# A change to a kernel

A Trainium2 kernel in Tile. Each change is traced through the code before it is run; then its result is given, and at the end why.

## The inputs

From the reference program:

~~~python
D_MODEL = 1024
BATCH = 1
SEQ = 1024
DEPTH = 1
HEAD_DIM = 64
BLOCK = 128
RMS_EPS = 1e-6
SUBLN_EPS = 1e-5
A_HEADS = 4
A_QK = A_HEADS * 2 * HEAD_DIM
A_WIDTH = A_HEADS * 2 * HEAD_DIM
B_HEADS = 8
B_KV_HEADS = 2
B_GROUP = B_HEADS // B_KV_HEADS
B_WIDTH = B_HEADS * HEAD_DIM
B_KV = B_KV_HEADS * HEAD_DIM
WINDOW = 128
C_HEADS = 8
C_WIDTH = C_HEADS * HEAD_DIM
N_BRANCH = 3
SPLITS = (A_QK, A_QK, A_WIDTH, A_WIDTH,
          B_WIDTH, B_KV, B_KV, B_WIDTH,
          C_WIDTH, C_WIDTH, C_WIDTH, C_HEADS, C_WIDTH,
          N_BRANCH * D_MODEL)
D_IN = sum(SPLITS)
kernel_name = "hybrid_diff_swa_fox_gated_block"
_drawn_inputs = setup_inputs
def setup_inputs(seed: int = 0) -> dict:
    key = jax.random.key(seed)
    ks = jax.random.split(key, 16)
    f32 = jnp.float32
    nrm = lambda k, shape: jax.random.normal(k, shape, dtype=f32)
    return {
        "x": nrm(ks[0], (BATCH, SEQ, D_MODEL)),
        "norm_gain": 1.0 + 0.05 * nrm(ks[1], (DEPTH, D_MODEL)),
        "w_in": nrm(ks[2], (DEPTH, D_MODEL, D_IN)) * D_MODEL ** -0.5,
        "b_forget": 0.1 * nrm(ks[3], (DEPTH, C_HEADS)),
        "lambda_q1": 0.1 * nrm(ks[4], (DEPTH, HEAD_DIM)),
        "lambda_k1": 0.1 * nrm(ks[5], (DEPTH, HEAD_DIM)),
        "lambda_q2": 0.1 * nrm(ks[6], (DEPTH, HEAD_DIM)),
        "lambda_k2": 0.1 * nrm(ks[7], (DEPTH, HEAD_DIM)),
        "subln_gain": 1.0 + 0.05 * nrm(ks[8], (DEPTH, 2 * HEAD_DIM)),
        "sinks": 0.5 * nrm(ks[9], (DEPTH, B_HEADS)),
        "w_up_a": nrm(ks[10], (DEPTH, A_WIDTH, D_MODEL)) * A_WIDTH ** -0.5,
        "w_up_b": nrm(ks[11], (DEPTH, B_WIDTH, D_MODEL)) * B_WIDTH ** -0.5,
        "w_up_c": nrm(ks[12], (DEPTH, C_WIDTH, D_MODEL)) * C_WIDTH ** -0.5,
        "w_o": nrm(ks[13], (DEPTH, D_MODEL, D_MODEL)) * D_MODEL ** -0.5,
        "final_gain": 1.0 + 0.05 * nrm(ks[14], (D_MODEL,)),
    }
def setup_inputs(seed=0):
    import zlib
    import numpy as np
    out = dict(_drawn_inputs(seed))
    spreads = {}
    factors = {'b_forget': 5.764,
     'lambda_k1': 7.219,
     'lambda_q2': 7.594,
     'lambda_k2': 2.919,
     'subln_gain': 4.479,
     'sinks': 8.0}
    for name, (base, spread) in spreads.items():
        noise = np.random.default_rng([zlib.crc32(name.encode()), seed]).standard_normal(out[name].shape)
        drawn = base * np.exp(spread * noise) if base else spread * noise
        out[name] = __import__('jax').numpy.asarray(drawn.astype(out[name].dtype))
    for name, factor in factors.items():
        out[name] = (out[name] * factor).astype(out[name].dtype)
    return out
~~~

## The kernel

This version passes the check below. Parts that the changes do not touch are left out, as marked.

~~~python
import math
from contextlib import ExitStack
import concourse.bass as bass
import concourse.tile as tile
from concourse import mybir
from concourse.masks import make_identity
from concourse._compat import with_exitstack
F32 = mybir.dt.float32
F32R = mybir.dt.float32r
AF = mybir.ActivationFunctionType
ALU = mybir.AluOpType
PSUM = bass.MemoryType.PSUM
DRAM = bass.MemoryType.DRAM
P = 128
S = 1024
D = 1024
NK = D // P
NB = S // P
NEG = -1.0e30
RMS_EPS = 1e-6
QA, KA, VA, GA = 0, 512, 1024, 1536
QB, KB, VB, GB = 2048, 2560, 2688, 2816
QC, KC, VC, FC, GC = 3328, 3840, 4352, 4864, 4872
GM = 5384
SCALE = 0.125
SLOPES_A = [2.0 ** (-2 * (h + 1)) for h in range(4)]
SLOPES_B = [2.0 ** (-(h + 1)) for h in range(8)]
LAM_INIT = 0.8 - 0.6 * math.exp(0.0)
NST, NW, NSF = 5, 4, 4
NE, NF, NQK = 6, 3, 16
BP, BS, BT, BY = 2, 2, 2, 2
LAG, AHEAD, TVLAG = 2, 3, 1
NROW = 6
DIRECT = [(0, d) for d in range(8)] + [(2, d) for d in (6, 7, 4, 5, 2, 3, 0, 1)]
NLAST, GPART, NY, NSUM = 6, 2, 5, 8.0
GATE_AT = {"b": (0, 1, 2, 3, 4, 4, 5, 5), "c": (1, 1, 2, 2, 3, 4, 5, 5)}
FILL_END, FILL_Z = 8, 1.5
FILL_0, FILL_B, FILL_C, FILL_A = 28, 0.8, 0.6, 0.75
NPW, UPAHEAD, WARM = 3, 2, 14
UPS = [(br, d) for br in "bca" for d in range(NK)]
WO_AT = {5 + 2 * n: (m, t) for n, (m, t) in enumerate((m, t) for m in ((0, 0), 3, 2, (1, 0)) for t in range(2))}
WO_I = {(0, 0): 0, (1, 0): 1, (1, 1): 2, 1: 3, 2: 4, 3: 5, 4: 6}
@with_exitstack
def hybrid_block_kernel(ctx, tc, x, norm_gain, w_in, b_forget, lambda_q1, lambda_k1, lambda_q2, lambda_k2,
# ... lines 45 to 47 left out
    out = out[0]
    norm_gain = norm_gain[0]
    w_in = w_in[0].rearrange("(kt p) e -> p kt e", p=P)
    w_o = w_o[0]
    w_up = {"a": w_up_a[0], "b": w_up_b[0], "c": w_up_c[0]}
    const = ctx.enter_context(tc.tile_pool(name="const", bufs=1))
    hp_ = ctx.enter_context(tc.tile_pool(name="hp", bufs=1))
    wp = ctx.enter_context(tc.tile_pool(name="wp", bufs=NW))
    small = ctx.enter_context(tc.tile_pool(name="small", bufs=4))
    dram = ctx.enter_context(tc.tile_pool(name="dram", bufs=1, space=DRAM))
    vd = dram.tile([S, 9, 2 * P], F32, name="vd")
    qd = dram.tile([2, 21 * P, S], F32, name="qd")
    cd = dram.tile([8, S], F32, name="cd")
    yd = {b: dram.tile([512, S], F32, name=f"yd_{b}") for b in "abc"}
    gmd = dram.tile([3, NK, P, S], F32, name="gmd")
    sgd = dram.tile([3, 4, P, S], F32, name="sgd")
    ssd = dram.tile([4, S], F32, name="ssd")
    rd = dram.tile([32, P], F32, name="rd")
    wod = dram.tile([7, 2, P, 4, 512], F32, name="wod")
    ident = const.tile([P, P], F32, name="ident")
    make_identity(nc, ident)
    A = 0.5 ** (1 / 3)
    eps_t = const.tile([P, 1], F32, name="eps_t")
    nc.vector.memset(eps_t, RMS_EPS / (A * A))
    def rstd_of(ss):
        s = small.tile([P, 1], F32, name="rx_s")
        nc.scalar.activation(s, ss, AF.Sqrt, bias=eps_t, scale=1.0 / (D * A * A))
        v = small.tile([P, 1], F32, name="rx_v")
        nc.vector.tensor_scalar(out=v, in0=ss, scalar1=-1.0 / D, scalar2=-RMS_EPS, op0=ALU.mult, op1=ALU.add)
        r = small.tile([P, 1], F32, name="rx_r")
        nc.vector.reciprocal(r, s)
        t = small.tile([P, 1], F32, name="rx_t")
        nc.vector.tensor_scalar(out=t, in0=r, scalar1=r, scalar2=v, op0=ALU.mult, op1=ALU.mult)
        nc.vector.scalar_tensor_tensor(t, t, 3.0 * A * A, r, ALU.add, ALU.mult)
        return t
    def split(src, hi, lo, act=False, eng=nc.gpsimd):
        if act:
            nc.scalar.copy(hi, src)
        else:
            nc.gpsimd.tensor_scalar(out=hi, in0=src, scalar1=1.0, scalar2=1.0, op0=ALU.mult, op1=ALU.mult)
        return eng.tensor_tensor(lo, src, hi.bitcast(F32), ALU.subtract)
    def mm3(ps, w, r, start=True, stop=True, n=4):
        for k in range(n):
            nc.tensor.matmul(ps, w[0][:, k, :], r[0][:, k, :], start=start and k == 0, stop=False)
            nc.tensor.matmul(ps, w[0][:, k, :], r[1][:, k, :], start=False, stop=False)
            nc.tensor.matmul(ps, w[1][:, k, :], r[0][:, k, :], start=False, stop=stop and k == n - 1)
    hb = {}
    for i in range(2):
        for j in range(2):
            hb[i, j] = [hp_.tile([P, 4, 512], F32R, name=f"h{i}{j}{t}", tag="h", bufs=8) for t in "hl"]
    sink_bc = const.tile([P, 8], F32, name="sink_bc")
    nsink = const.tile([P, 8], F32, name="nsink")
    bf_bc = const.tile([P, 8], F32, name="bf_bc")
    nlam = const.tile([P, 1], F32, name="nlam")
    qscale_b = const.tile([P, 4], F32, name="qscale_b")
    for h in range(8):
        nc.vector.memset(qscale_b[64 * (h % 2):64 * (h % 2) + 64, h // 2:h // 2 + 1], SCALE / SLOPES_B[h])
    lf = const.tile([P, NB, 8], F32, name="lf")
    ugains = const.tile([P, 1], F32, name="ugains")
    dens = const.tile([P, 32], F32, name="dens")
    ones = const.tile([P, 2], F32R, name="ones")
    nc.vector.memset(ones.bitcast(F32), 1.0)
    nc.scalar.activation(nlam, ones[:, 0:1].bitcast(F32), AF.Sqrt)
    behind = [None]
    def load_st(src):
        st = wp.tile([P, 4, P], F32, name="w_st", bufs=NST)
        behind[0] = nc.sync.dma_start(st, src)
        return st
    def load_half(col0, i):
        return load_st(w_in[:, 4 * i:4 * i + 4, col0:col0 + P])
    def operand(st, act=False):
        wh = wp.tile([P, 4, P], F32R, name="w_hi", bufs=NW)
        wl = wp.tile([P, 4, P], F32R, name="w_lo", bufs=NW)
        split(st, wh, wl, act)
        return wh, wl
    def direct_tile(col0, psum, act=False):
        w = [operand(load_half(col0, i), act) for i in range(2)]
        for c in range(2):
            ps = psum()
            mm3(ps, w[0], hb[0, c], stop=False)
            mm3(ps, w[1], hb[1, c], start=False)
            yield c, ps
    def strassen(a1, a2, b, psum, s_tile, u_tile, plus=None, act=True, early=False):
        (a11, a12), (a21, a22) = a1, a2
        def comb(x, y, op):
            t = s_tile()
            nc.vector.tensor_tensor(t, x, y, op)
            return t
# ... lines 136 to 173 left out
        mm3(q, operand(a22, act), b[4])
        if plus is not None:
            nc.vector.tensor_tensor(u3, u3, plus, ALU.add)
        nc.vector.tensor_tensor(u3, u3, q, ALU.subtract)
        yield 1, 0, u3
    v_cols = ([(VB, 128), (VC, 256)], [(VA, 128), (VC + 256, 256)], [(VA + 128, 128), (VA + 256, 256)])
    with tc.tile_pool(name="blk", bufs=8) as blk, \
            tc.tile_pool(name="ps_t", bufs=3, space=PSUM) as ps_t, \
            tc.tile_pool(name="ps_m", bufs=5, space=PSUM) as ps_m:
        def psum1():
            return ps_m.tile([P, 512], F32, name="pm")
        with tc.tile_pool(name="xp", bufs=2) as xp:
            last = {}
            def load_x(sb):
                xt = xp.tile([P, D], F32, name="xt", bufs=3)
                nc.sync.dma_start(xt, x[sb * P:(sb + 1) * P, :])
                return xt
            def prep(sb, xt):
                hr = xp.tile([P, D], F32, name="hr", bufs=3)
                ss = small.tile([P, 1], F32, name="ss")
                nc.scalar.activation(hr, xt, AF.Square, accum_out=ss)
                rstd = rstd_of(ss)
                j, o = divmod(sb, 4)
                for i in range(2):
                    cols = slice(i * 512, i * 512 + 512)
                    nc.vector.scalar_tensor_tensor(hr[:, cols], xt[:, cols], rstd, gain[:, cols], ALU.mult, ALU.mult)
                    pt = ps_t.tile([P, 4, P], F32, name="pt")
                    for k in range(4):
                        nc.tensor.transpose(pt[:, k, :], hr[:, (4 * i + k) * P:(4 * i + k + 1) * P], ident)
                    hs = hb[i, j][0][:, :, o * P:(o + 1) * P]
                    ls = hb[i, j][1][:, :, o * P:(o + 1) * P]
                    nc.scalar.copy(hs, pt)
                    last["dve"] = nc.vector.tensor_tensor(ls, pt, hs.bitcast(F32), ALU.subtract)
            def t_part(o, ms):
                sl = slice(o * P, o * P + P)
                def tmp():
                    return xp.tile([P, 4, P], F32, name="ts", tag="ts", bufs=6)
                def whole(pair, eng):
                    r = tmp()
                    eng.tensor_tensor(r, pair[0][:, :, sl].bitcast(F32), pair[1][:, :, sl].bitcast(F32), ALU.add)
                    return r
                def diff(a, b, eng):
                    r = tmp()
                    eng.tensor_tensor(r, a, b, ALU.subtract)
                    return r
                def put(m, r, eng):
                    hi, lo = (t[:, :, sl] for t in tb[m])
                    nc.scalar.copy(hi, r)
                    eng.tensor_tensor(lo, r, hi.bitcast(F32), ALU.subtract)
                v, g = nc.vector, nc.gpsimd
                if 2 in ms:
                    r12 = whole(hb[0, 1], v)
                    r22 = whole(hb[1, 1], v)
                    put(3, diff(r22, r12, v), g)
                    t1 = diff(r12, whole(hb[0, 0], g), v)
                    put(2, diff(r22, t1, v), g)
                else:
                    r2 = whole(tb[2], v)
                    put(1, diff(whole(hb[1, 1], g), r2, v), g)
                    put(4, diff(r2, whole(hb[1, 0], g), v), v)
            def load_vw(ch, dma=nc.sync):
                n = 392 if ch == 0 else 384
                w = []
                if ch == 0:
                    fc = xp.tile([P, 8, 8], F32, name="fc", bufs=1)
                for i in range(2):
                    wh = blk.tile([P, 4, n], F32R, name=f"vw_h{ch}{i}", tag="blk", padded_shape=[P, 4, 512])
                    wl = blk.tile([P, 4, n], F32R, name=f"vw_l{ch}{i}", tag="blk", padded_shape=[P, 4, 512])
                    (c0, n0), (c1, n1) = v_cols[ch]
                    for k0, nk, o, c, cn in ((0, 4, 0, c0, n0), (0, 2, n0, c1, n1), (2, 2, n0, c1, n1)):
                        ws = wp.tile([P, nk, cn], F32, name=f"vw_s{ch}", tag="w_st", bufs=NST)
                        dma.dma_start(ws, w_in[:, 4 * i + k0:4 * i + k0 + nk, c:c + cn])
                        last["lo"] = split(ws, wh[:, k0:k0 + nk, o:o + cn], wl[:, k0:k0 + nk, o:o + cn], True)
                    w.append((wh, wl))
                if ch == 0:
                    nc.sync.dma_start(fc, w_in[:, :, FC:FC + 8])
                    for i in range(2):
                        split(fc[:, 4 * i:4 * i + 4, :], w[i][0][:, :, 384:392], w[i][1][:, :, 384:392], True)
                return w, n
            def v_block(ch, w, n, sb):
                j, o = divmod(sb, 4)
                pv = psum1()
                for i in range(2):
                    for k in range(4):
                        a_hi, a_lo = (hb[i, j][t][:, k, o * P:(o + 1) * P] for t in range(2))
                        f, l = i == 0 and k == 0, i == 1 and k == 3
                        nc.tensor.matmul(pv[:, :n], a_hi, w[i][0][:, k, :], start=f, stop=False)
                        nc.tensor.matmul(pv[:, :n], a_hi, w[i][1][:, k, :], start=False, stop=False)
                        nc.tensor.matmul(pv[:, :n], a_lo, w[i][0][:, k, :], start=False, stop=l)
                vt = xp.tile([P, 3, 2 * P], F32R, name="vt")
                for a, u0, nu, wd in (((0, 0, 3, 64),), ((128, 0, 2, 64), (0, 2, 1, 128)), ((0, 0, 3, 128),))[ch]:
                    src = pv[:, a:a + P * nu].rearrange("p (g e) -> p g e", e=wd)
                    dst = vt[:, u0:u0 + nu, :].rearrange("p u (g t e) -> p (u g) t e", t=2, e=wd)
                    nc.scalar.copy(dst[:, :, 0, :], src)
                    nc.vector.tensor_tensor(dst[:, :, 1, :], src, dst[:, :, 0, :].bitcast(F32), ALU.subtract)
                if ch == 0:
                    nc.vector.tensor_tensor(lf[:, sb, :], pv[:, 384:392], bf_bc, ALU.add)
                nc.sync.dma_start(vd[sb * P:(sb + 1) * P, 3 * ch:3 * ch + 3, :], vt.bitcast(F32))
            def late_consts():
                nc.sync.dma_start(sink_bc, sinks[0].partition_broadcast(P))
                nc.vector.tensor_scalar_mul(nsink, sink_bc, -1.0)
                nc.sync.dma_start(bf_bc, b_forget[0].partition_broadcast(P))
                nc.sync.dma_start(ugains, subln_gain[0].unsqueeze(1))
                nc.vector.tensor_scalar_mul(ugains, ugains, 1.0 - LAM_INIT)
            def forget():
                lf2 = lf.rearrange("p a b -> p (a b)")
                az = xp.tile([P, 64], F32, name="az", bufs=1)
                nc.vector.scalar_tensor_tensor(az, lf2, -1.0, lf2, ALU.mult, ALU.min)
                ez = xp.tile([P, 64], F32, name="ez", bufs=1)
                nc.scalar.activation(ez, az, AF.Exp)
                u = xp.tile([P, 64], F32, name="u1", bufs=1)
                nc.vector.tensor_scalar_add(u, ez, 1.0)
                lu = xp.tile([P, 64], F32, name="lu", bufs=1)
                nc.scalar.activation(lu, u, AF.Ln)
                nc.vector.tensor_scalar_add(u, u, -1.0)
                zr = xp.tile([P, 64], F32, name="zr", bufs=1)
# ... lines 290 to 296 left out
                lfT, cT = (xp.tile([P, S], F32, name=f"fg{t}", tag="hr", bufs=3)[:8, :] for t in range(2))
                for half in range(2):
                    pt = ps_t.tile([P, 4, P], F32, name="ptc", tag="pt")
                    for j in range(4):
                        nc.tensor.transpose(pt[:8, j, :], lf[:, half * 4 + j, :], ident)
                    nc.vector.tensor_copy(lfT[:, half * 512:half * 512 + 512], pt[:8].rearrange("p a b -> p (a b)"))
                nc.vector.tensor_tensor_scan(out=cT, data0=lfT, data1=lfT, initial=0.0, op0=ALU.add, op1=ALU.min)
                nc.sync.dma_start(cd, cT)
            def lambdas():
                lam = xp.tile([P, 6, 64], F32, name="lam", tag="hr", bufs=3, padded_shape=[P, 16, 64])
                lam_t, lam_e = lam[:, 4, :2], lam[:, 5, :2]
                for j, v in enumerate((lambda_q1, lambda_k1, lambda_q2, lambda_k2)):
                    nc.sync.dma_start(lam[:, j, :], v[0].partition_broadcast(P))
                for j in range(2):
                    nc.vector.tensor_tensor_reduce(out=lam[:, 2 * j, :], in0=lam[:, 2 * j, :], in1=lam[:, 2 * j + 1, :],
                                                   op0=ALU.mult, op1=ALU.add, scale=1.0, scalar=0.0,
                                                   accum_out=lam_t[:, j:j + 1])
                nc.scalar.activation(lam_e, lam_t, AF.Exp)
                nc.vector.tensor_tensor(nlam, lam_e[:, 1:2], lam_e[:, 0:1], ALU.subtract)
                nc.vector.tensor_scalar_add(nlam, nlam, -LAM_INIT)
            warm = xp.tile([P, 512], F32R, name="warm", tag="vt", bufs=2, padded_shape=[P, 768])
            nc.gpsimd.memset(warm.bitcast(F32), 1.0)
            pw = psum1()
            for n in range(WARM):
                nc.tensor.matmul(pw, warm[:, :P], warm, start=True, stop=True)
            order = [0, 4, 1, 5, 2, 6, 3, 7]
            gain = xp.tile([P, D], F32, name="gain", bufs=1)
            nc.scalar.dma_start(gain, norm_gain.partition_broadcast(P))
            xts = {sb: load_x(sb) for sb in order[:2]}
            w0 = load_vw(0)
            for sb in order[2:]:
                xts[sb] = load_x(sb)
            late_consts()
            prep(0, xts[0])
            prep(4, xts[4])
            for n, sb in enumerate(order):
                v_block(0, *w0, sb)
                if n + 2 < NB:
                    prep(order[n + 2], xts[order[n + 2]])
            w0 = load_vw(1)
            for sb in range(NB):
                v_block(1, *w0, sb)
                if sb == 1:
                    lambdas()
                if sb == 3:
                    forget()
            w0 = load_vw(2)
            tb = {}
            for m in (2, 3):
                tb[m] = [blk.tile([P, 4, 512], F32R, name=f"t{m}{t}", tag="blk") for t in range(2)]
            for sb in range(NB):
                v_block(2, *w0, sb)
                if sb % 2:
                    with tc.issue_after(last["dve"].ins), tc.issue_after(last["lo"].ins):
                        t_part(sb // 2, (2, 3))
            for m in (1, 4):
                tb[m] = [blk.tile([P, 4, 512], F32R, name=f"t{m}{t}", tag="blk") for t in range(2)]
            for o in range(4):
                t_part(o, (1, 4))
        with tc.tile_pool(name="qkp", bufs=2, reuse_waits="tile") as qkp:
            def spill(row, scale, c, src):
                hi = qkp.tile([P, 512], F32R, name="qk_hi", bufs=3)
                lo = qkp.tile([P, 512], F32R, name="qk_lo", bufs=3)
                if isinstance(scale, float):
                    nc.scalar.activation(hi, src, AF.Copy, scale=scale)
                else:
                    nc.scalar.activation(hi, src, AF.Identity, scale=scale)
                nc.vector.scalar_tensor_tensor(lo, src, scale, hi.bitcast(F32), ALU.mult, ALU.subtract)
                for t, v in enumerate((hi, lo)):
                    nc.sync.dma_start(qd[t, row * P:row * P + P, c * 512:c * 512 + 512], v.bitcast(F32))
            for c, ps in direct_tile(KB, psum1, True):
                spill(20, 1.0, c, ps)
            def silu(row):
                def put(c, src):
                    sg = qkp.tile([P, 512], F32, name="sg", tag="qk_hi", bufs=3)
                    nc.scalar.activation(sg, src, AF.Sigmoid)
                    nc.vector.tensor_tensor(sg, src, sg, ALU.mult)
                    nc.sync.dma_start(sgd[row // 4, row % 4, :, c * 512:c * 512 + 512], sg)
                return put
            def sigm(bi, d):
                def put(c, src):
                    sg = qkp.tile([P, 512], F32, name="sg", tag="qk_hi", bufs=3)
                    nc.scalar.activation(sg, src, AF.Sigmoid)
                    nc.sync.dma_start(gmd[bi, d, :, c * 512:c * 512 + 512], sg)
                return put
            def qk(row, scale):
                return lambda c, src: spill(row, scale, c, src)
            tb.update(hb)
            def put(dst, k, src):
                hi, lo = (qkp.tile([P, 512], F32R, name=f"pw{t}", tag="pw", bufs=NPW) for t in "hl")
                split(src, hi, lo, True)
                for t, v in enumerate((hi, lo)):
                    nc.sync.dma_start(dst[t, :, k, :], v.bitcast(F32))
            def prepare():
                for k in range(4):
                    bs = []
                    for i in range(2):
                        for c in range(2):
                            t = qkp.tile([P, 512], F32, name="ws", bufs=4)
                            r0 = (4 * i + k) * P
                            with tc.issue_after(behind[0].ins):
                                nc.sync.dma_start(t, w_o[r0:r0 + P, c * 512:c * 512 + 512])
                            bs.append(t)
# ... lines 400 to 425 left out
            tiles += [(QB + t * P, qk(16 + t, qscale_b[:, t:t + 1])) for t in range(4)]
            for bi, col in enumerate((GA, GB, GC)):
                tiles += [(col + t * P, silu(4 * bi + t)) for t in range(4)]
            tiles += [(GM + (bi * NK + d) * P, sigm(bi, d)) for bi in (0, 2, 1) for d in range(NK)
                      if (bi, d) not in DIRECT]
            for n in range(0, len(tiles), 2):
# ... lines 432 to 434 left out
                for j, c, src in strassen(*[[load_half(tiles[n + j][0], i) for i in range(2)] for j in range(2)], tb, psum1,
                                          lambda: qkp.tile([P, 4, P], F32, name="w_sf", bufs=NSF),
                                          lambda: qkp.tile([P, 512], F32, name="u", bufs=6)):
                    tiles[n + j][1](c, src)
                    if n >= 2 and j == c:
                        next(prep_, None)
                first.close()
            for _ in prep_:
                pass
    cur = {}
    def fillers():
        for tiles, halves in ([([t], (1, 0)) for t in DIRECT[:-NLAST]] + [(DIRECT[-NLAST:], (1,)), (DIRECT[-NLAST:], (0,))]):
            for bi, d in tiles:
                w = [operand(load_half(GM + bi * D + d * P, i)) for i in range(2)]
                for c in halves:
                    ps = cur["psum"]()
                    for i in range(2):
                        for k in range(4):
                            f, l = i == 0 and k == 0, i == 1 and k == 3
                            r = hb[i, c]
                            nc.tensor.matmul(ps, w[i][0][:, k, :], r[0][:, k, :], start=f, stop=False)
                            nc.tensor.matmul(ps, w[i][0][:, k, :], r[1][:, k, :], start=False, stop=False)
                            nc.tensor.matmul(ps, w[i][1][:, k, :], r[0][:, k, :], start=False, stop=l)
                            if l:
                                pool, tg, nb = cur["row"]
                                gr = pool.tile([P, 512], F32, name="gr", tag=tg, bufs=nb)
# ... lines 461 to 467 left out
    def gate_tiles(br):
        yg[br] = [[hp_.tile([P, 4, 512], F32R, name=f"yg_{br}{c}{t}", tag="h", bufs=8) for t in range(2)]
                  for c in range(2)]
    def gate_load(br, t, c):
        sl = slice(c * 512, c * 512 + 512)
        srcs = [yd[br][t * P:t * P + P, sl], sgd["abc".index(br), t, :, sl]]
        if br == "a":
            srcs.append(rd[t * NB + 4 * c:t * NB + 4 * c + 4, :].rearrange("a b -> (a b)").partition_broadcast(P))
        ts = []
        for n, src in enumerate(srcs):
            pool, tg, nb = cur["row"] if n == 0 else (wp, "w_st", NST)
            ts.append(pool.tile([P, 512], F32, name="gate", tag=tg, bufs=nb))
            nc.sync.dma_start(ts[n], src)
        return ts
    def gate(br, t, c, ts):
        yt = ts[0]
        if br == "a":
            nc.vector.scalar_tensor_tensor(yt, yt, ugains, ts[2], ALU.mult, ALU.mult)
        nc.vector.tensor_tensor(yt, yt, ts[1], ALU.mult)
        split(yt, yg[br][c][0][:, t, :], yg[br][c][1][:, t, :], True, nc.vector)
    def gate_steps(br):
        ts = {}
        def load(n):
            ts[n] = gate_load(br, n % 4, n // 4)
        return [(lambda n=n: load(n), lambda n=n: gate(br, n % 4, n // 4, ts[n])) for n in range(8)]
    with tc.tile_pool(name="at", bufs=2, reuse_waits="tile") as at, \
            tc.tile_pool(name="ps_p", bufs=BP, space=PSUM, reuse_waits="tile") as ps_p, \
            tc.tile_pool(name="ps_s", bufs=BS, space=PSUM, reuse_waits="tile") as ps_s, \
            tc.tile_pool(name="ps_t2", bufs=BT, space=PSUM, reuse_waits="tile") as ps_t2, \
            tc.tile_pool(name="ps_y", bufs=BY, space=PSUM, reuse_waits="tile") as ps_y, \
            tc.manual_schedule(engines={mybir.EngineType.PE}):
        def psum2():
            return ps_p.tile([P, 512], F32, name="pj")
        cur["psum"] = psum2
        cur["row"] = at, "y_st", NY
        owed = [0.0]
        left = [16 * len(DIRECT)]
        cur["keep"] = FILL_END
        def fill(n):
            owed[0] += n
            while owed[0] >= 1:
                owed[0] -= 1
                if left[0] > cur["keep"]:
                    left[0] -= 1
                    next(filler)
        def load_rows(row, m, parts):
            r = slice(row * P + 64 * m, row * P + 64 * m + 64)
            ts = [None, None]
            for c in (1, 0):
                ts[c] = at.tile([P, 512], F32R, name="qk", tag="qk", bufs=NQK)
                for d, t in enumerate(parts):
                    nc.sync.dma_start(ts[c][64 * d:64 * d + 64, :].bitcast(F32), qd[t, r, c * 512:c * 512 + 512])
            return ts
        def load_q(row, m):
            return load_rows(row, m, (0, 1))
        def load_k(row, m):
            return [load_rows(row, m, (t, t)) for t in range(2)]
        def load_v(unit):
            v = at.tile([P, NB, 2 * P], F32R, name="v")
            nc.sync.dma_start(v.bitcast(F32), vd[:, unit, :].rearrange("(kb p) e -> p kb e", p=P))
            return v
        def scores(xq, kk, i, k0, n):
            ps = ps_s.tile([P, 512], F32, name="sc")
            q = xq[i // 4][:, (i % 4) * P:(i % 4) * P + P]
            c, o = divmod(k0, 512)
            n = max(n, 256)
            for t in range(2):
                nc.tensor.matmul(ps[:, :n], q, kk[t][c][:, o:o + n], start=t == 0, stop=t == 1)
            return ps
        def s_cost(n):
            return 2 * max(n, 256) / 2400
        def softmax_rows(xq, kk, i, cuts, bias, scale, tag, done):
            L = P * (i + 1)
            st_ = {"m": None}
            def chunk(k0, n, last):
                ps = scores(xq(), kk(), i, k0, n)
                if k0 == 0:
                    st_["e"] = at.tile([P, S], F32, name="e_" + tag, tag="f" if tag == "a2" else "e",
                                       bufs=NF if tag == "a2" else NE)
                e = st_["e"]
                m2 = small.tile([P, 1], F32, name="m")
                m = st_["m"]
                nc.vector.tensor_tensor_reduce(out=e[:, k0:k0 + n], in0=ps[:, :n], in1=bias(k0, n), op0=ALU.add,
                                               op1=ALU.min, scale=-scale, scalar=1.0e30 if m is None else m,
                                               accum_out=m2)
                st_["m"] = m2
                if last:
                    den = small.tile([P, 1], F32, name="den")
                    nc.scalar.activation(e[:, :L], e[:, :L], AF.Exp, bias=m2, scale=-1.0, accum_out=den)
                    r = small.tile([P, 1], F32, name="r")
                    nc.vector.reciprocal(r, den)
                    done(e, r, den)
            ends = cuts[1:] + [L]
            return [(s_cost(z - a), lambda a=a, z=z: chunk(a, z - a, z == L)) for a, z in zip(cuts, ends)]
        def normalise(e, r):
            nc.gpsimd.tensor_scalar(out=e, in0=e, scalar1=r, scalar2=1.0, op0=ALU.mult, op1=ALU.mult)
        ptz = [at.tile([P, 2, 512], F32R, name=f"ptz{j}", bufs=1) for j in range(2)]
# ... lines 565 to 567 left out
        def transposed(srcs, a=0):
            tp = ps_t2.tile([P, 512], F32, name="tp")
            for o, blk_ in srcs:
                nc.tensor.transpose(tp[:, o:o + P], blk_, ident)
            if a:
                nz[0] += 1
                pt = ptz[nz[0] % 2]
            else:
                pt = at.tile([P, 2, 512], F32R, name="pt", bufs=2)
            nc.scalar.copy(pt[:, 0, a:], tp[:, a:])
            nc.vector.tensor_tensor(pt[:, 1, a:], tp[:, a:], pt[:, 0, a:].bitcast(F32), ALU.subtract)
            return pt
        def pv_pair(g, w, lhs, nmm, done):
            st_ = {}
            ta, va = [], []
            for t in range(g + 1):
                last = t == g
                order = [2 * t + 1, 2 * t] if last else [2 * t, 2 * t + 1]
                def tr(t=t, last=last, order=order):
                    srcs = []
                    for j, kb in enumerate(order):
                        if kb <= 2 * g:
                            srcs.append((256 * j, w[2 * g][:, kb * P:kb * P + P]))
                        srcs.append((256 * j + P, w[2 * g + 1][:, kb * P:kb * P + P]))
                    st_[t] = transposed(srcs, P if last else 0)
                def pv(t=t, last=last, order=order):
                    if t == 0:
                        st_["y"] = ps_y.tile([P, 512], F32, name="y")
                    y = st_["y"]
                    mms = [(lt, st_[t][:, part, 256 * j:256 * j + 256]) for j, kb in enumerate(order)
                           for lt, part in lhs(kb)]
                    for n, (l_, r_) in enumerate(mms):
                        nc.tensor.matmul(y[:, :256], l_, r_, start=t == 0 and n == 0, stop=last and n == len(mms) - 1)
                    if last:
                        done(y)
                ta.append((0.44, tr))
                va.append((0.107 * 2 * nmm, pv))
            return ta, va
        def store_y64(y, n, dst):
            t = at.tile([64, 512], F32, name="y_lo", tag="y_st", bufs=NY)
            nc.scalar.copy(t[:, :n], y[64:128, :n])
            nc.vector.tensor_tensor(t[:, :n], y[0:64, :n], t[:, :n], ALU.add)
            nc.sync.dma_start(dst, t[:, :n] if len(dst.shape) == 2 else t[:, :n].rearrange("p (a b) -> p a b", b=P))
        posA = at.tile([P, S], F32, name="posA", bufs=1)
        nc.gpsimd.iota(posA, [[1, S]], base=-896, channel_multiplier=-1, allow_small_or_imprecise_dtypes=True)
        nc.gpsimd.affine_select(out=posA, in_=posA, pattern=[[-1, S]], compare_op=ALU.is_ge, fill=NEG, base=896,
                                channel_multiplier=1)
        posB = at.tile([P, 2 * P], F32, name="posB", bufs=1)
# ... lines 616 to 620 left out
        def part_b(u, kv, i):
            W = P if i == 0 else 2 * P
            nblk = W // P
            st_ = {}
            def score(hh):
                h = 4 * kv + hh
                if hh == 0:
                    st_["m"] = small.tile([P, 4], F32, name="m4")
                    st_["d"] = small.tile([P, 4], F32, name="d4")
                    st_["e"] = [at.tile([P, 2, 2 * P], F32, name="eb", tag="e", bufs=NE, padded_shape=[P, 2, 512])
                                for _ in range(2)]
                    st_["es"] = []
                m4, d4 = st_["m"], st_["d"]
                k0 = max(i - 1, 0) * P
                ps = ps_s.tile([P, 512], F32, name="sc")
                q = u["q"][hh][i // 4][:, (i % 4) * P:(i % 4) * P + P]
                for t in range(2):
                    nc.tensor.matmul(ps[:, :2 * P], q, u["k"][t][:, k0:k0 + 2 * P], start=t == 0, stop=t == 1)
                e = st_["e"][hh // 2][:, hh % 2, :W]
                nc.vector.tensor_tensor_reduce(out=e, in0=ps[:, :W], in1=posB[:, 2 * P - W:], op0=ALU.add,
# ... lines 641 to 644 left out
                if hh == 3:
                    s4 = small.tile([P, 4], F32, name="s4")
# ... lines 647 to 649 left out
                    r4 = small.tile([P, 4], F32, name="r4")
# ... lines 651 to 653 left out
            def tr(b):
                st_[b] = transposed([(hh * P, st_["es"][hh][:, b * P:b * P + P]) for hh in range(4)])
            def pv(b):
                if b == 0:
                    st_["y"] = ps_y.tile([P, 512], F32, name="y")
                lt = vb["v"][:, i - nblk + 1 + b, P * kv:P * kv + P]
                for part in range(2):
                    nc.tensor.matmul(st_["y"], lt, st_[b][:, part, :], start=b == 0 and part == 0,
                                     stop=b == nblk - 1 and part == 1)
                if b == nblk - 1:
                    store_y64(st_["y"], 512,
                              yd["b"].rearrange("(h e) s -> e h s", e=64)[:, 4 * kv:4 * kv + 4, i * P:(i + 1) * P])
            return ([(0.22, lambda hh=hh: score(hh)) for hh in range(4)], [(0.44, lambda b=b: tr(b)) for b in range(nblk)],
                    [(0.43, lambda b=b: pv(b)) for b in range(nblk)], lambda: None)
        def part_c(u, hp, hh, g):
            h = 2 * hp + hh
            q0 = 2 * g * P
            L = q0 + 2 * P
            st_ = {}
            w = {}
            def prep():
                if "ck" not in u:
                    u["ck"] = at.tile([P, S], F32, name="ck", tag="f", bufs=NF)
                    nc.sync.dma_start(u["ck"], cd[h].partition_broadcast(P))
                ck = u["ck"]
                dk = st_["dk"] = at.tile([P, S], F32, name="dk", tag="f", bufs=NF)
                nc.gpsimd.tensor_scalar(out=dk[:, :L], in0=ck[:, :L], scalar1=-1.0, scalar2=ck[:, q0:q0 + 1],
                                        op0=ALU.mult, op1=ALU.add)
                nc.gpsimd.affine_select(out=dk[:, L - P:L], in_=dk[:, L - P:L], pattern=[[-1, P]],
                                        compare_op=ALU.is_ge, fill=NEG, base=0, channel_multiplier=1)
            def done(i, e, r):
                n = P * (i + 1)
                normalise(e[:, :n], r)
                w[i] = e
                if i == 2 * g + 1:
                    dk = st_["dk"]
                    nc.gpsimd.affine_select(out=dk[:, q0:q0 + P], in_=dk[:, q0:q0 + P], pattern=[[-1, P]],
                                            compare_op=ALU.is_ge, fill=NEG, base=0, channel_multiplier=1)
            sa = []
            for i in (2 * g + 1, 2 * g):
                sa += softmax_rows(lambda: u["q"], lambda: u["k"], i, [0] if i < 4 else [0, 512],
                                   lambda k0, n: st_["dk"][:, k0:k0 + n], 1.0, "c", lambda e, r, d, i=i: done(i, e, r))
            def lhs(kb):
                lt = u["v"][:, kb, P * hh:P * hh + P]
                return [(lt, 0), (lt, 1)]
            ta, va = pv_pair(g, w, lhs, 2, lambda y: store_y64(y, 256, yd["c"][h * 64:h * 64 + 64,
                                                                               g * 256:g * 256 + 256]))
            return sa, ta, va, prep
        def part_a(u, h, g):
            w = {}
            es = {}
            def done(m, i, e, r, den):
                es[m, i] = e, r, den
                if m:
                    L = P * (i + 1)
                    (e1, r1, d1), (e2, r2, _) = es[0, i], es[1, i]
                    nc.vector.scalar_tensor_tensor(r2, r2, nlam, d1, ALU.mult, ALU.mult)
                    nc.vector.tensor_copy(dens[:, h * NB + i:h * NB + i + 1], d1)
                    nc.scalar.activation(e2[:, :L], e2[:, :L], AF.Identity, scale=r2)
                    nc.gpsimd.tensor_tensor(e1[:, :L], e1[:, :L], e2[:, :L], ALU.add)
                    w[i] = e1
            sa = []
            for i in (2 * g, 2 * g + 1):
                L = P * (i + 1)
                for m in range(2):
                    sa += softmax_rows(lambda m=m: u["q"][m], lambda m=m: u["k"][m], i, [0] if i < 4 else [0, 512],
                                       lambda k0, n, L=L: posA[:, S - L + k0:S - L + k0 + n], SLOPES_A[h],
                                       "a%d" % (m + 1), lambda e, r, d, m=m, i=i: done(m, i, e, r, d))
            def lhs(kb):
                v = u["v"]
                return [(v[:, kb, 0:P], 0), (v[:, kb, 0:P], 1), (v[:, kb, P:2 * P], 0)]
            def store(y):
                ya = at.tile([P, 512], F32, name="ya", tag="y_st", bufs=NY)
# ... lines 727 to 729 left out
                y2 = at.tile([P, 2, 256], F32R, name="y2", tag="y_st", bufs=NY)
                nc.gpsimd.tensor_tensor(ya[:, 256:], ya[:, :256], ya[:, :256], ALU.mult)
                split(ya[:, 256:], y2[:, 0, :], y2[:, 1, :], True)
                def sums():
                    pn = cur["psum"]()
                    for t in range(2):
                        nc.tensor.matmul(pn[:2, :256], ones, y2[:, t, :], start=t == 0, stop=t == 1)
                    nc.scalar.copy(ya[:1, :256], pn[:1, :256])
                    nc.sync.dma_start(ssd[h:h + 1, cols], ya[:1, :256])
                after(NSUM, sums)
            ta, va = pv_pair(g, w, lhs, 3, store)
            return sa, ta, va, lambda: None
        vb = {}
        def load_b(u, kv):
            if kv == 0:
                vb["v"] = load_v(0)
            r = slice(20 * P + 64 * kv, 20 * P + 64 * kv + 64)
            u["k"] = []
            for t in range(2):
                tg = ("e", NE) if kv and t else ("f", NF)
                k = at.tile([P, S], F32R, name=f"kb{kv}{t}", tag=tg[0], bufs=tg[1])
                for d in range(2):
                    nc.sync.dma_start(k[64 * d:64 * d + 64, :].bitcast(F32), qd[t, r, :])
                u["k"].append(k)
            u["q"] = [load_q(16 + 2 * kv + t, m) for t in range(2) for m in range(2)]
        vc = {}
        def load_c(u, hp, hh):
            if hh == 0:
                vc[hp] = load_v(1 + hp)
            u["v"] = vc[hp]
            u["q"] = load_q(hp, hh)
            u["k"] = load_k(4 + hp, hh)
        def load_a(u, h):
            u["v"] = load_v(5 + h)
            u["q"], u["k"] = [None, None], [None, None]
            for m in range(2):
                u["q"][m] = load_q(8 + h, m)
                u["k"][m] = load_k(12 + h, m)
        parts = []
        for kv in range(2):
            u = {}
            parts += [((lambda u=u, kv=kv: load_b(u, kv)) if i == 0 else None, "b", part_b(u, kv, i)) for i in range(NB)]
        for hp in range(4):
            for hh in range(2):
                u = {}
                parts += [((lambda u=u, hp=hp, hh=hh: load_c(u, hp, hh)) if g == 3 else None, "c", part_c(u, hp, hh, g))
                          for g in (3, 2, 1, 0)]
        for h in range(4):
            u = {}
            parts += [((lambda u=u, h=h: load_a(u, h)) if g == 3 else None, "a", part_a(u, h, g)) for g in (3, 2, 1, 0)]
        rate = {"b": FILL_B, "c": FILL_C, "a": FILL_A}
        pending_v = []
# ... lines 782 to 785 left out
        def after(t, f):
            later.append((clock[0] + t, f))
        def tick(c):
            clock[0] += c
            for e in list(later):
                if e[0] <= clock[0]:
                    later.remove(e)
                    e[1]()
        gq = [gb[0][0]] + [f for n in range(8) for f in ([gb[n + 1][0]] if n < 7 else []) + [gb[n][1]]]
        for n in range(len(parts) + LAG):
            if "free" in cur:
                if "b" not in yg:
# ... lines 798 to 800 left out
                del gq[:GPART]
            while ahead < min(n + AHEAD + 1, len(parts)):
                if parts[ahead][0]:
                    parts[ahead][0]()
                if ahead >= len(parts):
                    break
                ahead += 1
            if n == 0:
                fill(FILL_0)
                parts[0][2][3]()
            if n + 1 < len(parts):
                parts[n + 1][2][3]()
            sa = list(parts[n][2][0]) if n < len(parts) else []
            tv = []
            if n >= LAG:
                _, ta, va, _ = parts[n - LAG][2]
                for t, v in zip(ta, va):
                    tv.append(t)
                    pending_v.append(v)
                    if len(pending_v) > TVLAG:
                        tv.append(pending_v.pop(0))
            if n == len(parts) + LAG - 1:
                tv += pending_v
            kind = parts[min(n, len(parts) - 1)][1]
            cs, ct = sum(c for c, _ in sa), sum(c for c, _ in tv)
            ps_, pt_ = 0.0, 0.0
            while sa or tv:
                if sa and (not tv or (ps_ + 0.5 * sa[0][0]) * ct <= (pt_ + 0.5 * tv[0][0]) * cs):
                    c, f = sa.pop(0)
                    ps_ += c
# ... lines 831 to 842 left out
    with tc.tile_pool(name="st", bufs=2, reuse_waits="tile") as st, \
            tc.tile_pool(name="ps_3", bufs=8, space=PSUM, reuse_waits="tile") as ps_3:
        def psum3():
            return ps_3.tile([P, 512], F32, name="p3")
        def row_tile(src):
            t = st.tile([P, 512], F32, name="row", bufs=NROW)
            nc.sync.dma_start(t, src)
            return t
        def block(pool, n, tg, nb):
            return [pool.tile([P, 4, 512], F32R, name=f"{n}{t}", tag=tg, bufs=nb) for t in range(2)]
        cur["psum"] = psum3
        cur["row"] = st, "row", NROW
        mt = st.tile([P, NK, S], F32, name="mt", bufs=1)
        def norm_rstd():
            pn = psum3()
            nc.tensor.transpose(pn[:32, :P], dens, ident)
            d = st.tile([32, P], F32, name="n_d", bufs=1)
            nc.vector.tensor_copy(d, pn[:32, :P])
            v = st.tile([32, P], F32, name="n_v", bufs=1)
# ... lines 862 to 864 left out
            s = st.tile([32, P], F32, name="n_s", bufs=1)
# ... lines 866 to 873 left out
        def load_up(n):
            br, d = UPS[n]
            upt[n] = wp.tile([P, 4, P], F32, name="w_st", bufs=NST)
            upt[n, "dma"] = nc.sync.dma_start(upt[n], w_up[br].rearrange("(kt p) d -> p kt d", p=P)[:, :, d * P:d * P + P])
# ... lines 878 to 894 left out
        def load_wo(m, t, behind):
            if t == 0:
                pool, tg = (hp_, "h") if m in ((1, 1), 1, 4) else (st, "wo")
                wo[m] = block(pool, "wo", tg, 8)
            with tc.issue_after(behind.ins):
                nc.sync.dma_start(wo[m][t].bitcast(F32), wod[WO_I[m], t])
# ... lines 901 to 907 left out
        fg = [st.tile([P, 512], F32, name="fg", bufs=2) for _ in range(2)]
# ... lines 909 to 932 left out
        for sb in range(NB // 2):
            pair = (sb, sb + 4)
            halves = [[mt[:, 4 * i:4 * i + 4, s * P:s * P + P] for i in range(2)] for s in pair]
            xs = hp_.tile([P, 4, 512], F32, name="xs", tag="h", bufs=8)
            for j, s in enumerate(pair):
                nc.sync.dma_start(xs[:, 2 * j:2 * j + 2, :], x[s * P:s * P + P, :].rearrange("p (c e) -> p c e", c=2))
            ss2 = [small.tile([P, 2], F32, name="ss2") for _ in pair]
            seen = [0, 0]
            res = {}
            for j, c, u in strassen(*halves, wo, psum3,
                                    lambda: wp.tile([P, 4, P], F32, name="w_sf", tag="w_st", bufs=NST),
                                    lambda: st.tile([P, 512], F32, name="u", tag="row", bufs=NROW), xs[:, 2, :],
# ... lines 945 to 952 left out
                if seen[j] == 2:
                    ss = small.tile([P, 1], F32, name="ss")
# ... lines 955 to 960 left out
_INS = ['x', 'norm_gain', 'w_in', 'b_forget', 'lambda_q1', 'lambda_k1', 'lambda_q2', 'lambda_k2', 'subln_gain', 'sinks',
        'w_up_a', 'w_up_b', 'w_up_c', 'w_o', 'final_gain']
_OUTS = [((1, 1024, 1024), 'float32')]
def kernel(**inputs):
# ... lines 965 to 971 left out
    for name in _INS:
        a = _np.ascontiguousarray(inputs[name])
        arrays[f"in_{name}_dram"] = a
        args.append(nc.dram_tensor(f"in_{name}_dram", a.shape, _mybir.dt.from_np(a.dtype), kind="ExternalInput").ap())
    for i, (shape, dtype) in enumerate(_OUTS):
        dt = _mybir.dt.from_np(_np.dtype(dtype))
        args.append(nc.dram_tensor(f"out_{i}_dram", shape, dt, kind="ExternalOutput").ap())
# ... lines 979 to 984 left out
~~~

## The check

Each version is built for the chip and then run in the instruction-level simulator with its race detector on. The run must end, and the outputs must be finite and agree with the reference within bounds. A version can fail by a data race, a semaphore race, a deadlock, NaN or inf, wrong values, a read of memory that it has not written, or a refusal by the build. The simulator fills memory that was never written with NaN and refuses most reads of bytes that still belong to an earlier tile. Tile gives a tile its slot at its first write; tiles of one tag take their slots in the order in which the code first writes them, while other ready work may be reordered; a deadlock over slots is found when the kernel is built.

## Change 1, to the kernel above

~~~diff
--- before.py
+++ after.py
@@ -231,18 +231,20 @@
                     r2 = whole(tb[2], v)
                     put(1, diff(whole(hb[1, 1], g), r2, v), g)
                     put(4, diff(r2, whole(hb[1, 0], g), v), v)
-            def load_vw(ch, dma=nc.sync):
+            def load_vw(ch, mid=lambda: None):
                 n = 392 if ch == 0 else 384
                 w = []
                 if ch == 0:
                     fc = xp.tile([P, 8, 8], F32, name="fc", bufs=1)
                 for i in range(2):
+                    if i:
+                        mid()
                     wh = blk.tile([P, 4, n], F32R, name=f"vw_h{ch}{i}", tag="blk", padded_shape=[P, 4, 512])
                     wl = blk.tile([P, 4, n], F32R, name=f"vw_l{ch}{i}", tag="blk", padded_shape=[P, 4, 512])
                     (c0, n0), (c1, n1) = v_cols[ch]
                     for k0, nk, o, c, cn in ((0, 4, 0, c0, n0), (0, 2, n0, c1, n1), (2, 2, n0, c1, n1)):
                         ws = wp.tile([P, nk, cn], F32, name=f"vw_s{ch}", tag="w_st", bufs=NST)
-                        dma.dma_start(ws, w_in[:, 4 * i + k0:4 * i + k0 + nk, c:c + cn])
+                        nc.sync.dma_start(ws, w_in[:, 4 * i + k0:4 * i + k0 + nk, c:c + cn])
                         last["lo"] = split(ws, wh[:, k0:k0 + nk, o:o + cn], wl[:, k0:k0 + nk, o:o + cn], True)
                     w.append((wh, wl))
                 if ch == 0:
@@ -250,16 +252,15 @@
                     for i in range(2):
                         split(fc[:, 4 * i:4 * i + 4, :], w[i][0][:, :, 384:392], w[i][1][:, :, 384:392], True)
                 return w, n
-            def v_block(ch, w, n, sb):
+            def v_block(ch, w, n, sb, turns=((0, 0), (0, 1), (1, 0)), whole=False):
                 j, o = divmod(sb, 4)
                 pv = psum1()
-                for i in range(2):
-                    for k in range(4):
-                        a_hi, a_lo = (hb[i, j][t][:, k, o * P:(o + 1) * P] for t in range(2))
-                        f, l = i == 0 and k == 0, i == 1 and k == 3
-                        nc.tensor.matmul(pv[:, :n], a_hi, w[i][0][:, k, :], start=f, stop=False)
-                        nc.tensor.matmul(pv[:, :n], a_hi, w[i][1][:, k, :], start=False, stop=False)
-                        nc.tensor.matmul(pv[:, :n], a_lo, w[i][0][:, k, :], start=False, stop=l)
+                mms = [(i, k, t) for i in range(2) for k in range(4) for t in turns]
+                if whole:
+                    mms.sort(key=lambda e: turns.index(e[2]))
+                for m, (i, k, (a, b)) in enumerate(mms):
+                    nc.tensor.matmul(pv[:, :n], hb[i, j][a][:, k, o * P:(o + 1) * P], w[i][b][:, k, :], start=m == 0,
+                                     stop=m == len(mms) - 1)
                 vt = xp.tile([P, 3, 2 * P], F32R, name="vt")
                 for a, u0, nu, wd in (((0, 0, 3, 64),), ((128, 0, 2, 64), (0, 2, 1, 128)), ((0, 0, 3, 128),))[ch]:
                     src = pv[:, a:a + P * nu].rearrange("p (g e) -> p g e", e=wd)
@@ -320,19 +321,21 @@
             for n in range(WARM):
                 nc.tensor.matmul(pw, warm[:, :P], warm, start=True, stop=True)
             order = [0, 4, 1, 5, 2, 6, 3, 7]
+            xts = {0: load_x(0)}
             gain = xp.tile([P, D], F32, name="gain", bufs=1)
-            nc.scalar.dma_start(gain, norm_gain.partition_broadcast(P))
-            xts = {sb: load_x(sb) for sb in order[:2]}
-            w0 = load_vw(0)
+            nc.sync.dma_start(gain, norm_gain.partition_broadcast(P))
+            w0 = load_vw(0, lambda: xts.update({4: load_x(4)}))
             for sb in order[2:]:
                 xts[sb] = load_x(sb)
-            late_consts()
-            prep(0, xts[0])
-            prep(4, xts[4])
+            with tc.high_priority():
+                prep(0, xts[0])
             for n, sb in enumerate(order):
-                v_block(0, *w0, sb)
-                if n + 2 < NB:
-                    prep(order[n + 2], xts[order[n + 2]])
+                if n == 1:
+                    late_consts()
+                v_block(0, *w0, sb, ((0, 0), (1, 0), (0, 1)), n < 3)
+                for m in range(1, 3) if n == 0 else (n + 2,):
+                    if m < NB:
+                        prep(order[m], xts[order[m]])
             w0 = load_vw(1)
             for sb in range(NB):
                 v_block(1, *w0, sb)
~~~

### Trace

1. Hunks in order.
- `load_vw`: the `dma` parameter becomes `mid`, called once before the i=1 half; staging loads (tag "w_st", 5 slots) go on `nc.sync`.
- `v_block`: gains `turns` and `whole`; the 24 matmuls into one `pm` bank come from a list `mms`.
- Start-up: x block 0 is loaded first, `gain` moves from the scalar queue to sync, and x block 4 loads inside `load_vw(0)`.
- `prep(0)` goes inside `tc.high_priority()`, and `prep(4)` moves into the loop.
- `late_consts()` moves from before the loop to its n == 1 trip. It touches `sink_bc`, `nsink`, `bf_bc` and `ugains`.

2. `load_vw`. For ch=0 the i=0 pass makes `vw_h00`, `vw_l00` and three `w_st` loads. At i=1 `mid()` runs `xts.update({4: load_x(4)})`, then come three more loads. `load_vw(1)` and `load_vw(2)` use the no-op default. No printed call passes `dma`. Six staging tiles on five slots: the sixth waits for the first tile's `split` readers, which depend only on its own load. `wh` and `wl` still come from tag "blk" in the same order. This closes on `last["lo"] = split(ws, ...)`, which needs nothing loaded later.

3. `v_block` matmuls. Is the accumulation group still well formed? `mms` has 2 × 4 × 3 = 24 entries. `start=m == 0` sets it on entry 0 only, and `stop` on entry 23. With `whole` the stable sort gives eight of `turns[0]`, eight of `turns[1]`, eight of `turns[2]`; entry 0 is (0, 0, (0, 0)). In `(a, b)`, `a` picks hb hi/lo and `b` picks the weight hi/lo, so (0,0), (1,0), (0,1) are hi·hi, lo·hi, hi·lo. These are the same three products, and no (1,1) appears. The Trainium skill's PSUM page says that a first matmul with `first_mm` clears the bank's bits and later ones add; the group has one bank (392 fp32 of 512) and one such first. For ch 1 and 2 the default `turns` gives the old order. The parameter `whole` is local to `v_block`, so the `whole` function in `t_part` is not shadowed. Closed; only the rounding order changes.

4. x loads. Tag "xt" has 3 slots. First writes run 0, 4, 1, 5, 2, 6, 3, 7. Block 5 needs block 0 released by `prep(0)`; block 2 needs `prep(4)`; block 7, eighth, needs block 2 released. Does any prep wait on something behind these loads? `prep(0)` needs x 0 and `gain`, both issued on sync ahead of the weights. `prep(4)` needs x 4, issued before the second weight half. `prep(1)` needs x 1, whose slot is free from the start. Each later load waits on a prep whose x is issued ahead of it. Those preps take `hr` (3 slots) and `pt` (3 banks), which are released by activations, transposes, copies and `nc.vector` operations. No printed cycle arises.

5. Prep coverage. At n=0, `range(1, 3)` gives m = 1, 2: `prep(4)` and `prep(1)`. At n=1, m=3: `prep(5)`. At n=5, m=7: `prep(7)`. At n=6 and 7, m = 8 and 9 fail `m < NB`. With `prep(0)` ahead of the loop, all eight occur once, each before its `v_block`: trip n=1 uses block 4, prepared at n=0. Closed by those indices.

6. `gain` is written by `nc.sync.dma_start(gain, ...)` before `prep(0)` in the code, so its reader has a producer. The operand is the same broadcast row source on another DMA queue. `tc.high_priority()` affects order among ready work; nothing printed gives it power to drop a dependency.

7. `late_consts`. Who reads its four tiles, and when? `sink_bc` and `nsink` are not read by any printed line of this stage, and `ugains` is read in `gate`, far later. `bf_bc` differs. `v_block` holds `if ch == 0: nc.vector.tensor_tensor(lf[:, sb, :], pv[:, 384:392], bf_bc, ALU.add)`. The only printed write to `bf_bc` is `nc.sync.dma_start(bf_bc, b_forget[0].partition_broadcast(P))`, inside `late_consts`.

8. The loop by hand:
- n=0, sb=0: `if n == 1` is false, so `late_consts` is not called. `v_block(0, *w0, 0, ...)` runs with ch=0 and emits the add that reads all 8 columns of `bf_bc`.
- n=1, sb=4: `late_consts()` emits the DMA into `bf_bc`, then `v_block` for block 4 reads it properly.
- n=7, sb=7: reads the written value.
So exactly one of eight adds, the one for `lf[:, 0, :]`, precedes the write in the code.

9. Could the scheduler put the DMA ahead of that add and save it? Dependencies are drawn from access history in code order, so the add has no producer for `bf_bc`, and the later DMA is a write after that read, ordered behind it. Is there an earlier write elsewhere? `bf_bc = const.tile([P, 8], ...)` only declares it; const has one buffer for that name, and the nearby memsets cover `eps_t`, `qscale_b` and `ones`. The omitted parts of `forget` come after all of ch 0. Nothing printed closes the suspicion: the add reads 32 bytes per partition that no instruction has written.

10. Consequences if the read were let through: NaN would enter `lf[:, 0, :]`, the first block of the cumulative forget sum scanned in `forget`, then `cd` and branch c. That is downstream of the read itself. A builder objection to reading a tile that has no slot yet is possible, but no printed line shows it.

11. Weighing. The accumulation, slot, prep and weight changes close. The certain fault, on every schedule, is the n=0 add reading `bf_bc` before `late_consts` fills it at n=1. The forecast is a read of never-written memory, ahead of any NaN in the output; a refusal by the build is a lesser possibility.

Verdict before the run: it reads memory that it has not written, or goes out of bounds (chance of passing: 3 in 100).

### Result

The version read memory that it had not written, or went out of bounds.

~~~text
RuntimeError: Attempt to read data for sbuf tensor bf_bc_97 (id: 18) accessed memory that's uninitialized
~~~

## Trying a fix

Steps 7 and 8 found this fault. The tensor `bf_bc_97` of the message is the tile `bf_bc`, read by the add into `lf[:, 0, :]` at n == 0. A repair has to place `late_consts()` ahead of the first `v_block`, still behind the x and weight loads.

~~~diff
--- before.py
+++ after.py
@@ -331,5 +331,5 @@
                 prep(0, xts[0])
             for n, sb in enumerate(order):
-                if n == 1:
+                if n == 0:
                     late_consts()
                 v_block(0, *w0, sb, ((0, 0), (1, 0), (0, 1)), n < 3)
~~~

With the call on trip 0, the DMA into `bf_bc` stands before all eight adds in code order, so each add has a producer and waits for it. `late_consts` needs nothing from the loop, and each tile that it writes first has its own name and one buffer in `const`, so it adds no slot wait. `prep(0)` still stands ahead of it. The remaining risk is a second fault in the new load order or in `tc.high_priority()`, hidden until now; steps 2 to 6 found none. Chance of passing: 91 in 100.

The patched version passed the check.

The run confirms that the call at `n == 0` gives every add into `lf` a producer, and that nothing else stops this version in the simulator; the patched version was not run on a chip. The patch cures the fault. It gives up only the place of `late_consts()` behind block 0's `v_block` and behind `prep(4)` and `prep(1)`. The try's sentence that a repair has to place `late_consts()` ahead of the first `v_block` is too strict. By the printed code, moving just the `bf_bc` load ahead, and leaving the other constants at n == 1, would also mend it; that form was not run.

## Why change 1 failed

The deciding rule comes from the code's order: Tile draws dependencies from the access history as the code is traced, so a read traced before any write gets no producer. In the kernel before the change, `late_consts()` stood ahead of the loop and protected the add.

A chip would be harmed (not run): the add would take whatever bytes the SBUF held, and the log-forget input of block 0, which feeds the scan into `cd`, would be wrong.

The trace in hindsight. Step 8 decided it, and step 9 closed the escape through reordering. Recounted: 24 matmuls with one start and one stop, 392 of 512 columns, six staging tiles on five slots, eight preps and 32 bytes per partition all hold. One sentence of step 7 is false: it says that no printed line of this stage reads `sink_bc`, but `late_consts` reads it in `nc.vector.tensor_scalar_mul(nsink, sink_bc, -1.0)`. That read follows its own DMA, so the verdict does not change. Step 10's doubt, a builder objection to a tile without a slot, is settled: the version was built and the simulator stopped at the read. The patched version keeps the other hunks, so the closings of steps 2 to 6 on operands, slots and preps are supported by a simulator run of them together.

To carry over. When a call that loads constants is moved into a loop under a trip condition, list every tile it writes and check each read that now stands before the call in code order, on earlier trips or on the same trip, since Tile orders a later write behind an earlier read.
